# A change to a kernel

A Trainium2 kernel in Tile. Each change is traced through the code before it is run; then its result is given, and at the end why.

## The inputs

From the reference program:

~~~python
D_MODEL = 1024
BATCH = 1
SEQ = 256
DEPTH = 2
GRID_W = 64
CTX_LEN = 256
EPS = 1e-6
N_MOD = 9
MIX_W = D_MODEL
POOL_W = MIX_W // 4
GLA_W = MIX_W // 4
ATT_W = MIX_W // 4
FNET_W = MIX_W - POOL_W - GLA_W - ATT_W
POOL_WINDOWS = (2, 4, 8, 16)
POOL_GW = POOL_W // len(POOL_WINDOWS)
GLA_HEADS = 4
GLA_DV = GLA_W // GLA_HEADS
GLA_DK = GLA_DV // 2
GLA_RANK = 16
GLA_TAU = 16.0
GLA_CHUNK = 64
ATT_HD = 64
ATT_QH = ATT_W // ATT_HD
ATT_KVH = 2
ATT_GROUP = ATT_QH // ATT_KVH
ROPE_FREQS = ATT_HD // 4
ROPE_THETA = 10000.0
Q_BLOCK = 128
FNET_HEADS = 4
FNET_HD = FNET_W // FNET_HEADS
D_FF = 2816
PROJ_SIZES = (POOL_W,
              GLA_HEADS * GLA_DK, GLA_HEADS * GLA_DK, GLA_W, GLA_RANK, GLA_RANK, GLA_W,
              ATT_QH * ATT_HD, ATT_KVH * ATT_HD, ATT_KVH * ATT_HD,
              FNET_W)
D_IN = sum(PROJ_SIZES)
kernel_name = 'hybrid_parallel_group_diffusion_block'
_drawn_inputs = setup_inputs
def setup_inputs(seed: int = 0) -> dict:
    key = jax.random.key(seed)
    ks = jax.random.split(key, 24)
    f32 = jnp.float32
    L, D = DEPTH, D_MODEL
    def nrm(k, shape, s):
        return jax.random.normal(k, shape, f32) * s
    return {
        'x': nrm(ks[0], (BATCH, SEQ, D), 1.0),
        'c': nrm(ks[1], (BATCH, D), 1.0),
        'ctx': nrm(ks[2], (BATCH, CTX_LEN, D), 1.0),
        'c_ctx': nrm(ks[3], (D,), 1.0),
        'w_mod': nrm(ks[4], (L, D, N_MOD * D), 0.5 * D ** -0.5),
        'b_mod': nrm(ks[5], (L, N_MOD * D), 0.01),
        'norm_g': 1.0 + nrm(ks[6], (L, 3, D), 0.02),
        'ffn_wg': nrm(ks[7], (L, 2, D, D_FF), D ** -0.5),
        'ffn_wu': nrm(ks[8], (L, 2, D, D_FF), D ** -0.5),
        'ffn_wd': nrm(ks[9], (L, 2, D_FF, D), D_FF ** -0.5),
        'w_in': nrm(ks[10], (L, D, D_IN), D ** -0.5),
        'w_out': nrm(ks[11], (L, MIX_W, D), MIX_W ** -0.5),
        'pool_w': nrm(ks[12], (L, len(POOL_WINDOWS), POOL_GW, POOL_GW), POOL_GW ** -0.5),
        'pool_scale': 1.0 + nrm(ks[13], (L, POOL_W), 0.1),
        'gla_wa': nrm(ks[14], (L, 2, GLA_RANK, GLA_HEADS * GLA_DK), GLA_RANK ** -0.5),
        'gla_ba': nrm(ks[15], (L, 2, GLA_HEADS * GLA_DK), 0.1),
        'gla_norm': 1.0 + nrm(ks[16], (L, GLA_DV), 0.02),
        'att_qnorm': 1.0 + nrm(ks[17], (L, ATT_HD), 0.02),
        'att_knorm': 1.0 + nrm(ks[18], (L, ATT_HD), 0.02),
        'fnet_w': nrm(ks[19], (L, FNET_W, FNET_W), FNET_W ** -0.5),
        'final_norm': 1.0 + nrm(ks[20], (D,), 0.02),
    }
def setup_inputs(seed=0):
    import zlib
    import numpy as np
    out = dict(_drawn_inputs(seed))
    spreads = {}
    factors = {'b_mod': 4.073,
     'norm_g': 5.725,
     'pool_scale': 2.929,
     'gla_ba': 8.0,
     'gla_norm': 8.0,
     'att_qnorm': 8.0,
     'att_knorm': 8.0,
     'final_norm': 2.955}
    for name, (base, spread) in spreads.items():
        noise = np.random.default_rng([zlib.crc32(name.encode()), seed]).standard_normal(out[name].shape)
        drawn = base * np.exp(spread * noise) if base else spread * noise
        out[name] = __import__('jax').numpy.asarray(drawn.astype(out[name].dtype))
    for name, factor in factors.items():
        out[name] = (out[name] * factor).astype(out[name].dtype)
    return out
~~~

## The kernel

This version passes the check below. Parts that the changes do not touch are left out, as marked.

~~~python
from contextlib import ExitStack
import numpy as np
import concourse.bass as bass
import concourse.tile as tile
from concourse import mybir
from concourse._compat import with_exitstack
F32 = mybir.dt.float32
F32R = mybir.dt.float32r
U8 = mybir.dt.uint8
AF = mybir.ActivationFunctionType
ALU = mybir.AluOpType
AX = mybir.AxisListType
PSUM = bass.MemoryType.PSUM
P = 128
D = 1024
KB = D // P
NL = 256
T = 512
EPS = 1e-6
DFF = 2816
PARTS = ((0, 8), (8, 8), (16, 6))
LEVELS = (64, 32, 16, 8, 4, 2, 1)
CONST_COLS = (("trif", 128), ("trib", 128), ("strf", 128), ("strb", 128), ("hm", 256))
MIXC = sum(n for _, n in CONST_COLS)
def constants():
# ... lines 26 to 33 left out
    mix = np.concatenate([np.asarray(c[n], f64) for n, _ in CONST_COLS], axis=1).astype(np.float32)
    sel = np.zeros((P, 4, P))
    for k in range(4):
        for i in range(32):
            sel[np.arange(4) * 32 + i, k, 32 * k + i] = 1.0
    base = np.concatenate([np.eye(P), sel.reshape(P, 4 * P), np.ones((P, P))], axis=1).astype(np.float32)
    freqs = np.float32(10000.0) ** (-np.arange(16, dtype=np.float32) / np.float32(16))
    tok = np.arange(NL)
    ids = np.stack([(tok // 64).astype(np.float32), (tok % 64).astype(np.float32)], 0)
    d = np.arange(64)
# ... lines 44 to 46 left out
    rope = rope.transpose(2, 0, 1, 3).reshape(P, 256).astype(np.float32)
    n = np.arange(NL)
    an = 2 * np.pi * ((n[:, None] * n[None, :]) % NL) / NL
    sc = 1.0 / np.sqrt(256.0 * 64.0)
    dn = np.concatenate([np.cos(an[:, 0:129]) * sc, np.sin(an[:, 1:128]) * sc], axis=1)
    dn = dn.reshape(2, P, 256).transpose(1, 0, 2).reshape(P, 512)
    m = np.arange(64)
# ... lines 54 to 58 left out
    dft = np.concatenate([dn, dd.reshape(P, 256)], axis=1).astype(np.float32)
    inv = np.zeros((P, 2, NL))
    for blk in range(2):
        for hf in range(2):
            w = (2, 4, 8, 16)[2 * blk + hf]
            lo = np.clip(n - w // 2, 0, NL)
            hi = np.clip(n + w - w // 2, 0, NL)
            inv[64 * hf:64 * hf + 64, blk] = 1.0 / (hi - lo)
    inv = inv.reshape(P, 512).astype(np.float32)
    lm = np.zeros((P, len(LEVELS), P), np.float32)
    for k, s in enumerate(LEVELS):
        lm[:, k] = (p[:, None] // (2 * s) == p[None, :] // (2 * s)) & (p[:, None] // s != p[None, :] // s)
# ... lines 71 to 73 left out
def backbone_kernel(ctx: ExitStack, tc: tile.TileContext, a: dict, out: bass.AP):
    nc = tc.nc
    V, A, TE, SY = nc.vector, nc.scalar, nc.tensor, nc.sync
    cpool = ctx.enter_context(tc.tile_pool(name="cpool", bufs=1))
    wpool = ctx.enter_context(tc.tile_pool(name="wpool", bufs=3))
    npool = ctx.enter_context(tc.tile_pool(name="npool", bufs=1))
    ps = ctx.enter_context(tc.tile_pool(name="ps", bufs=4, space=PSUM))
    uid = [0]
    def nm(s):
        uid[0] += 1
        return f"{s}_{uid[0]}"
    def bank(tag="mm", lab="b"):
        bufs = {"mm": 3, "pa": 2, "sc": 1, "pt": 1, "aux": 1}[tag]
        return ps.tile([P, 512], F32, tag=tag, name=nm(lab), bufs=bufs)
    GQ = nc.gpsimd
    base = cpool.tile([P, 6 * P], F32, name="base")
    ident = base[:, 0:P]
    sel = base[:, P:5 * P].rearrange("p (c q) -> p c q", c=4)
    ones = base[:, 5 * P:6 * P]
    A.dma_start(base[:, 0:P], a["k_base"][:, 0:P])
    mhalf = cpool.tile([P, 8], F32, name="mhalf")
    V.memset(mhalf, -0.5)
    oneb = cpool.tile([P, 1], F32, name="oneb")
    V.memset(oneb, 1.0)
    xT = cpool.tile([P, KB, T], F32, name="xT")
    modT = [cpool.tile([P, 9, KB, 2], F32, name=f"modT{l}") for l in range(2)]
    gsc = [cpool.tile([P, 3, KB, 2], F32, name=f"gsc{l}") for l in range(2)]
    gate = [cpool.tile([P, 2, KB, 2], F32, name=f"gate{l}") for l in range(2)]
    scc = cpool.tile([P, KB, 2], F32, name="scc")
    vt = [cpool.tile([P, P], F32, name=f"vt{i}") for i in range(2)]
    def small_vectors(sp):
        vrow = [sp.tile([P, P], F32, name=f"vrow{l}") for l in range(2)]
        for l in range(2):
            V.memset(vrow[l][96:P, :], 0.0)
        A.dma_start(vrow[0][96:104, :], a["c"].rearrange("o (r q) -> (o r) q", q=P))
        A.dma_start(vrow[0][104:112, :], a["c_ctx"].rearrange("(r q) -> r q", q=P))
        A.dma_start(vrow[0][0:72, :], a["b_mod"][0].rearrange("(r q) -> r q", q=P))
        A.dma_start(vrow[0][72:96, :], a["norm_g"][0].rearrange("g (r q) -> (g r) q", q=P))
        GQ.dma_start(vrow[0][112:120, :], a["final_norm"].rearrange("(r q) -> r q", q=P))
        GQ.dma_start(vrow[1][0:72, :], a["b_mod"][1].rearrange("(r q) -> r q", q=P))
        GQ.dma_start(vrow[1][72:96, :], a["norm_g"][1].rearrange("g (r q) -> (g r) q", q=P))
        GQ.dma_start(vrow[1][96:100, :], a["pool_scale"].rearrange("l (r q) -> (l r) q", q=P))
        GQ.dma_start(base[:, P:], a["k_base"][:, P:])
        for l in range(2):
            pt = bank(("sc", "aux")[l], lab="pt")
            TE.transpose(pt[:, 0:P], vrow[l], ident)
            V.tensor_copy(vt[l], pt[:, 0:P])
        A.activation(scc, vt[0][:, 96:112].rearrange("p (v k) -> p k v", v=2), AF.Silu)
    def load_tokens(sp, tiles):
        n_ = 0
        ss = sp.tile([P, 4], F32, name="ss0")
        junk = sp.tile([P, D], F32, name="junk")
        for s, nmx in ((0, "x"), (1, "ctx")):
            for t in range(2):
                xr = tiles[s][:, t, :]
                SY.dma_start(xr, a[nmx][0, t * P:(t + 1) * P, :])
                A.activation(junk, xr, AF.Square, accum_out=ss[:, 2 * s + t:2 * s + t + 1])
                for hf in range(2):
                    pt = bank(("mm", "pa")[n_ % 2], lab="pt")
                    n_ += 1
                    for k in range(4):
                        TE.transpose(pt[:, k * P:(k + 1) * P], xr[:, (4 * hf + k) * P:(4 * hf + k + 1) * P], ident)
                    c0 = s * NL + t * P
                    V.tensor_copy(xT[:, 4 * hf:4 * hf + 4, c0:c0 + P],
                                  pt.rearrange("p (k q) -> p k q", k=4))
        return ss
    class First:
        def __init__(self, sp):
            self.sp = sp
            self.cp = sp.tile([P, KB, P], F32R, name="cparts")
            V.memset(self.cp.bitcast(F32), 0.0)
            cv = self.cp[:, :, 0:4].rearrange("p k (v h) -> p k v h", h=2)
            A.copy(cv[:, :, :, 0], scc)
            V.tensor_tensor(cv[:, :, :, 1], scc, cv[:, :, :, 0].bitcast(F32), ALU.subtract)
        def load(self, kb):
            raw = rawtile()
            for m in range(2):
                SY.dma_start(raw[:, :, m * P:(m + 1) * P],
                             a["w_mod"][0, :, m * D + kb * P:m * D + (kb + 1) * P].rearrange("(k p) c -> p k c", p=P))
            return raw
        def make(self, kb, raw):
            pm = bank("sc", lab="fm")
            for q in range(2):
                hi = self.sp.tile([P, 4, 256], F32R, tag="mh", name=nm("mh"), bufs=2)
                lo = self.sp.tile([P, 4, 256], F32R, tag="ml", name=nm("ml"), bufs=2)
                A.copy(hi, raw[:, 4 * q:4 * q + 4, :])
                V.tensor_tensor(lo, raw[:, 4 * q:4 * q + 4, :], hi.bitcast(F32), ALU.subtract)
                for k in range(4):
                    cp = self.cp[:, 4 * q + k, :]
                    TE.matmul(pm[:, 0:256], cp, hi[:, k, :], start=(q + k == 0), stop=False)
                    TE.matmul(pm[:, 0:256], cp, lo[:, k, :], start=False, stop=(q == 1 and k == 3))
            mrow = self.sp.tile([4, 256], F32, tag="mrow", name=nm("mrow"), bufs=2)
            A.copy(mrow, pm[0:4, 0:256])
            pt = bank("aux", lab="ft")
            for m in range(2):
                TE.transpose(pt[:, 4 * m:4 * m + 4], mrow[:, m * P:(m + 1) * P], ident[0:4, 0:4])
            msum = self.sp.tile([P, 2, 2], F32, tag="msum", name=nm("msum"), bufs=2)
            V.tensor_reduce(msum.rearrange("p m v -> p (m v)"), pt[:, 0:8].rearrange("p (q h) -> p q h", h=2),
                            axis=AX.X, op=ALU.add)
            bias = vt[0][:, 0:2 * KB].rearrange("p (m k) -> p m k", k=KB)[:, :, kb, None].broadcast_to((P, 2, 2))
            V.tensor_tensor(modT[0][:, 0:2, kb, :], msum, bias, ALU.add)
            V.tensor_scalar(gsc[0][:, 0, kb, :], modT[0][:, 1, kb, :], 1.0, vt[0][:, 72 + kb:73 + kb],
                            op0=ALU.add, op1=ALU.mult)
    ahead = []
    xtra = []
    turn = {"raw": 0, "hi": 0, "y": 0}
    nx = {"raw": 2, "hi": 2}
    def pick(tag, nb, own):
        if own is None:
            turn[tag] += 1
            own = not xtra or turn[tag] % (nb + nx[tag]) < nb
        if own or not xtra:
            return dict(pool=wpool, tag=tag, bufs=nb)
        return dict(pool=xtra[-1], tag="x" + tag, bufs=nx[tag])
    def rawtile(own=None):
        k = pick("raw", 2, own)
        return k.pop("pool").tile([P, 8, 256], F32, name=nm("raw"), **k)
    def wload(src, n, own=None):
        raw = rawtile(own)
        SY.dma_start(raw[:, 0:n, 0:src.shape[1]], src.rearrange("(k p) c -> p k c", p=P))
        return raw
    def wtiles(own=None):
        k = pick("hi", 3, own)
        pool, tag = k.pop("pool"), k.pop("tag")
        return (pool.tile([P, 8, P], F32R, tag=tag, name=nm("hi"), **k),
                pool.tile([P, 8, P], F32R, tag=tag + "l", name=nm("lo"), **k))
    def wsplit(raw, n, c0, own=None, pin=False):
        hi, lo = wtiles(own)
        i0 = A.copy(hi[:, 0:n, :], raw[:, 0:n, c0:c0 + P])
        i1 = V.tensor_tensor(lo[:, 0:n, :], raw[:, 0:n, c0:c0 + P], hi[:, 0:n, :].bitcast(F32), ALU.subtract)
        if pin:
            tc.keep_in_program_order(i0)
            tc.keep_in_program_order(i1)
        return hi, lo
    def ffn_raw(l, i, kind, f2, own=None):
        w = a["ffn_wg" if kind == "g" else "ffn_wu"][l, i]
        return wload(w[:, f2 * 256:f2 * 256 + 256], KB, own)
    def ffn_first(l, i):
        raws = {(k, 0): ffn_raw(l, i, k, 0, True) for k in ("g", "u")}
        return raws, {(k, f): wsplit(raws[k, 0], KB, f * P, True) for k, f in (("g", 0), ("u", 0), ("g", 1))}
    def mix_first(l):
        wi = a["w_in"][l]
        raw_r = wload(wi[:, 768:800], KB, True)
        raw_qk = wload(wi[:, 256:512], KB, True)
        rw = wtiles(True)[0]
        A.copy(rw[:, :, 0:32], raw_r[:, :, 0:32])
        V.tensor_tensor(rw[:, :, 32:64], raw_r[:, :, 0:32], rw[:, :, 0:32].bitcast(F32), ALU.subtract)
        return rw, [wsplit(raw_qk, KB, c, True) for c in (0, P)]
    def mm3(o, whl, ahl, kbs, n, tok0=0, first=True, last=True, k0=0):
        wh, wl = whl
        ah, al = ahl
        for q, kb in enumerate(kbs):
            st = first and q == 0
            sp_ = last and q == len(kbs) - 1
            mh = ah[:, k0 + kb, tok0:tok0 + n]
            TE.matmul(o, wh[:, kb, :], mh, start=st, stop=False)
            TE.matmul(o, wh[:, kb, :], al[:, k0 + kb, tok0:tok0 + n], start=False, stop=False)
            TE.matmul(o, wl[:, kb, :], mh, start=False, stop=sp_)
    def mod_finish(l, m0, m1, nv=2):
        for m in range(m0, m1):
            if m in (1, 4, 7):
                g = m // 3
                V.scalar_tensor_tensor(gsc[l][:, g, :, 0:nv], modT[l][:, m, :, 0:nv], 1.0,
                                       vt[l][:, 72 + 8 * g:80 + 8 * g, None].broadcast_to((P, KB, nv)),
                                       op0=ALU.add, op1=ALU.mult)
            if m in (2, 8):
                V.tensor_scalar_mul(gate[l][:, m // 6, :, 0:nv], modT[l][:, m, :, 0:nv], 0.5)
    class Mods:
        def __init__(self, pool, l, m0, m1):
            self.pool, self.l, self.m0, self.m1 = pool, l, m0, m1
            self.red = pool.tile([P, 9, 2, 32], F32, tag=f"red{m0}", name=nm("red"))
            self.steps = self._steps()
        def nvec(self, m):
            return 1 if self.l == 1 and m >= 5 else 2
        def _steps(self):
            l = self.l
            for m in range(self.m0, self.m1):
                nv = self.nvec(m)
                acc = [self.pool.tile([P, D], F32, tag=f"acc{v}", name=nm("acc")) for v in range(nv)]
                for kb in range(KB):
                    wm = self.pool.tile([P, D], F32, tag="wmb", name=nm("wmb"), bufs=2)
                    SY.dma_start(wm, a["w_mod"][l, kb * P:(kb + 1) * P, m * D:(m + 1) * D])
                    for v in range(nv):
                        if kb == 0:
                            ins = V.tensor_scalar_mul(acc[v], wm, scc[:, kb, v:v + 1])
                        else:
                            ins = V.scalar_tensor_tensor(acc[v], wm, scc[:, kb, v:v + 1], acc[v],
                                                         op0=ALU.mult, op1=ALU.add)
                        if v == 0:
# ... lines 263 to 265 left out
                for v in range(nv):
                    tr = self.pool.tile([P, D], F32, tag="tr", name=nm("tr"))
                    V.transpose(tr, acc[v])
                    V.tensor_reduce(self.red[:, m, v, :], tr.rearrange("p (b j) -> p b j", j=32),
                                    axis=AX.X, op=ALU.add)
                yield
            groups = [(self.m0, self.m1, self.nvec(self.m0))]
            for g0, g1, nv in groups:
                pt = bank(("sc", "pt", "aux")[uid[0] % 3], lab="pt")
                n = (g1 - g0) * nv * KB
                for m in range(g0, g1):
                    for c in range(4):
                        o = (m - g0) * nv * KB
                        TE.matmul(pt[:, o:o + nv * KB],
                                  sel[:, c, :],
                                  self.red[:, m, 0:nv].rearrange("p v (k c) -> p v k c", c=4)[:, :, :, c],
                                  start=(c == 0), stop=(c == 3))
                V.tensor_tensor(modT[l][:, g0:g1, :, 0:nv],
                                pt[:, 0:n].rearrange("p (m v k) -> p m k v", v=nv, k=KB),
                                vt[l][:, g0 * KB:g1 * KB].rearrange("p (m k) -> p m k", k=KB)[:, :, :, None]
                                .broadcast_to((P, g1 - g0, KB, nv)), ALU.add)
                mod_finish(l, g0, g1, nv)
            yield
        def run(self, n=1):
            for _ in range(n):
                if next(self.steps, "end") == "end":
                    return False
            return True
    def rsqrt(out, ps, tmp, scale):
        n = out.shape[-1]
        V.tensor_scalar(tmp, ps, scale, EPS, op0=ALU.mult, op1=ALU.add)
        nc.gpsimd.tensor_tensor(out, tmp, mhalf[:, 0:n], ALU.pow)
    class Stats:
        def __init__(self, S):
            self.S, self.n = S, len(S) * NL
            self.acc = npool.tile([P, T], F32, tag="ssacc", name=nm("ssacc"))
            self.sq = None
            self.pb = {}
            self.rr = {}
        def add(self, kb, s=None):
            c = slice(0, self.n) if s is None else slice(s * NL, (s + 1) * NL)
            if kb == 0:
                A.activation(self.acc[:, c], xT[:, kb, c], AF.Square)
                return
            if kb < KB - 1:
                sq = npool.tile([P, T], F32, tag="sq", name=nm("sq"))
# ... lines 312 to 314 left out
            if self.sq is None:
                self.sq = npool.tile([P, T], F32, tag="sqz", name=nm("sqz"))
            A.activation(self.sq[:, c], xT[:, kb, c], AF.Square)
        def fin(self, s, bc=True):
            pt = bank("sc", lab="ss")
            for k in range(2):
                c = slice((2 * s + k) * P, (2 * s + k + 1) * P)
                TE.matmul(pt[:, k:k + 1], self.acc[:, c], ones[:, 0:1], start=True, stop=False)
                TE.matmul(pt[:, k:k + 1], self.sq[:, c], ones[:, 0:1], start=False, stop=True)
            self.spread(s, pt[:, 0:2], bc)
        def spread(self, s, ss, bc=True, pb=None):
            ms = npool.tile([P, 2], F32, tag="ms", name=nm("ms"), bufs=2)
            rr = npool.tile([P, 2], F32, tag="rr", name=nm("rr"), bufs=2)
            rsqrt(rr, ss, ms, 1.0 / D)
            self.rr[s] = rr
            if not bc:
                return
            dg = npool.tile([P, 2, P], F32, tag="dg", name=nm("dg"))
            for k in range(2):
                V.tensor_scalar_mul(dg[:, k, :], ident, rr[:, k:k + 1])
            pb = bank(("pt", "aux")[s], lab="pb")[:, 0:NL] if pb is None else pb[:, s * NL:(s + 1) * NL]
            TE.matmul(pb, ones, dg.rearrange("p t q -> p (t q)"), start=True, stop=True)
            self.pb[s] = pb
    def adaln_kb(st, l, g, msh, xhl, s, kb):
        xh, xl = xhl
        c = slice(s * NL, (s + 1) * NL)
        tt = npool.tile([P, NL], F32, tag="tt", name=nm("tt"), bufs=3)
        V.scalar_tensor_tensor(tt, xT[:, kb, c], gsc[l][:, g, kb, s:s + 1], st.pb[s],
                               op0=ALU.mult, op1=ALU.mult)
        sh = modT[l][:, msh, kb, s:s + 1]
        A.activation(xh[:, kb, c], tt, AF.Identity, bias=sh)
        V.scalar_tensor_tensor(xl[:, kb, c], tt, sh, xh[:, kb, c].bitcast(F32), op0=ALU.add, op1=ALU.subtract)
    def xtiles():
        return tuple(npool.tile([P, KB, T], F32R, tag=x, name=nm(x)) for x in ("xh", "xl"))
    def adaln(st, l, g, msh):
        xhl = xtiles()
        for s in st.S:
            for kb in range(KB):
                adaln_kb(st, l, g, msh, xhl, s, kb)
        return xhl
    def residual(o, m, gt, s):
        c = slice(s * NL, (s + 1) * NL)
        V.scalar_tensor_tensor(xT[:, m, c], o[:, c], gt[:, m, s:s + 1], xT[:, m, c], op0=ALU.mult, op1=ALU.add)
    def down(m_raw, nk, order, yhl, gt, S, new, bg=(), nxt=None, done=lambda m: None):
        n = len(S) * NL
        for mp in range(0, KB, 2):
            last = mp == KB - 2 and new is not None
            rd = m_raw(mp, False if last else None)
            if not last:
                for j in range(2):
# ... lines 365 to 367 left out
                    for s in S:
                        residual(po, m, gt, s)
                    if new is not None:
                        new.add(m)
                        done(m)
                    for f in bg:
                        f()
                continue
            ws = [wsplit(rd, nk, j * P, False) for j in range(2)]
            if nxt:
                ahead.append(nxt())
            pos = [bank(("mm", "pa")[j], lab="po") for j in range(2)]
            for s in S:
                for j in range(2):
                    mm3(pos[j][:, s * NL:(s + 1) * NL], ws[j], yhl, order, NL, tok0=s * NL)
                    residual(pos[j], mp + j, gt, s)
                    new.add(mp + j, s)
                    done(mp + j)
                new.fin(s, bc=new.bc)
    def group_kb(outs, ahl, kb, c):
        ah, al = ahl
        for o, (wh, wl) in outs:
            TE.matmul(o[:, c], wh[:, kb, :], ah[:, kb, c], start=(kb == 0), stop=False)
            TE.matmul(o[:, c], wh[:, kb, :], al[:, kb, c], start=False, stop=False)
            TE.matmul(o[:, c], wl[:, kb, :], ah[:, kb, c], start=False, stop=(kb == KB - 1))
    def group(outs, ahl, S):
        for s in S:
            for kb in range(KB):
                group_kb(outs, ahl, kb, slice(s * NL, (s + 1) * NL))
    def half_ffn(l, i, S, st, mods_at=None, done=None, nxt=None):
        n = len(S) * NL
        new = None
        if st is not None:
            xhl = adaln(st, l, 2 * i, 6 * i)
        with tc.tile_pool(name=nm("ffn"), bufs=2) as fp:
            xtra.append(fp)
            raws, pre, early = {}, {}, {}
            boot = st is None
            if ahead:
                raws, first3 = ahead.pop()
            def chunk(kind, f, own=None):
                if (kind, f) in early:
                    return early.pop((kind, f))
                key = kind, f // 2
                if key not in raws:
                    raws[key] = ffn_raw(l, i, kind, f // 2, own)
                return wsplit(raws[key], KB, (f % 2) * P, own, pin=own is False or boot and f < 2)
            def pbank(kind):
                return bank("mm" if kind == "g" else "pa", lab="p" + kind)
            def hidden():
                return (fp.tile([P, 8, T], F32R, tag="hh", name=nm("hh"), bufs=1),
                        fp.tile([P, 8, T], F32R, tag="hl", name=nm("hl"), bufs=1))
            if st is None:
                xt = [fp.tile([P, 2, D], F32, tag=x, name=nm("xt"), bufs=1) for x in ("hh", "hl")]
                with tc.tile_pool(name="start", bufs=1) as sp:
                    small_vectors(sp)
                    ss = load_tokens(sp, xt)
                    st = Stats(S)
                    pb = bank("pt", lab="pb")
                    for s in S:
                        st.spread(s, ss[:, 2 * s:2 * s + 2], pb=pb)
                    xhl = xtiles()
                    first = First(sp)
                    raw = first.load(0)
                    first.make(0, raw)
                    for key in (("g", 0), ("u", 0), ("g", 1), ("u", 1), ("g", 2)):
                        pre[key] = (pbank(key[0]), chunk(*key))
                    for kb in range(KB):
                        for s in S:
                            adaln_kb(st, l, 0, 0, xhl, s, kb)
                        if kb + 1 < KB:
                            first.make(kb + 1, first.load(kb + 1))
                        group_kb(pre.values(), xhl, kb, slice(0, n))
            else:
                for key in (("g", 0), ("u", 0), ("g", 1)):
                    pre[key] = (pbank(key[0]), first3[key])
                group(pre.values(), xhl, S)
                for key in (("u", 1), ("g", 2)):
                    early[key] = chunk(*key, own=False)
                raws["u", 1] = ffn_raw(l, i, "u", 1, False)
                turn.update(hi=-1, raw=-1)
            mp_ = tc.tile_pool(name=nm("mods"), bufs=1)
            bga, bgb, flush = mods_at(mp_.__enter__()) if mods_at else ((), (), lambda: None)
            for f0, nf in PARTS:
                hh, hl = hidden()
                for j in range(nf):
                    pb = {}
                    for kind in ("g", "u"):
                        key = kind, f0 + j
                        if key in pre:
                            pb[kind] = pre[key][0]
                        else:
                            pb[kind] = pbank(kind)
                            mm3(pb[kind][:, 0:n], chunk(*key), xhl, range(KB), n)
                    sg = fp.tile([P, T], F32, tag="sg", name=nm("sg"))
                    hf = fp.tile([P, T], F32, tag="hf", name=nm("hf"))
                    A.activation(sg[:, 0:n], pb["g"][:, 0:n], AF.Silu)
                    V.tensor_tensor(hf[:, 0:n], pb["u"][:, 0:n], sg[:, 0:n], ALU.mult)
                    A.copy(hh[:, j, 0:n], hf[:, 0:n])
                    V.tensor_tensor(hl[:, j, 0:n], hf[:, 0:n], hh[:, j, 0:n].bitcast(F32), ALU.subtract)
                    for b in bga:
                        b()
                if f0 + nf == DFF // P:
                    new = Stats(S)
                    new.bc = done is None
                    flush()
                def rdn(mp, own):
                    return wload(a["ffn_wd"][l, i][f0 * P:(f0 + nf) * P, mp * P:(mp + 2) * P], nf, own)
                down(rdn, nf, range(nf), (hh, hl), gate[l][:, i], S, new, bgb, nxt, done or (lambda m: None))
            if mods_at:
                mp_.__exit__(None, None, None)
            xtra.pop()
        return new
    def mixer(l, st):
        co = l == 0
        NQ = T if co else NL
        S = (0, 1) if co else (0,)
        TL = (0, 1, 2, 3) if co else (0, 1)
        NT = len(TL)
# ... lines 487 to 489 left out
        def pool_(name):
            return ms.enter_context(tc.tile_pool(name=nm(name), bufs=1))
        fp, pp, ap_, gp = pool_("fnet"), pool_("pool"), pool_("att"), pool_("gp")
        mix = gp.tile([P, MIXC], F32, name=nm("mix"))
        SY.dma_start(mix, a["k_mix"])
# ... lines 495 to 498 left out
        lm = gp.tile([P, len(LEVELS) * P], U8, name=nm("lm"))
        lf = gp.tile([P, 2, T], F32, tag="E", name=nm("lf"), bufs=2)
        lfv = lf.rearrange("p a b -> p (a b)")[:, 0:len(LEVELS) * P]
        SY.dma_start(lfv, a["k_lm"])
        V.tensor_copy(lm, lfv)
        rows = gp.tile([P, 3, 64], F32, name=nm("rows"))
        for k, nme in enumerate(("gla_norm", "att_qnorm", "att_knorm")):
            SY.dma_start(rows[:, k, :], a[nme][l][None, :].broadcast_to((P, 64)))
        rT = gp.tile([65, T], F32, tag="E", name=nm("rT"), bufs=2)
        waug = gp.tile([65, 256], F32, name=nm("waug"))
# ... lines 509 to 513 left out
        SY.dma_start(waug[64:65, :], a["gla_ba"][l:l + 1].rearrange("o d c -> o (d c)"))
        def proj_fm(raw, c0, dst_cb, n=T):
            o = bank(lab="pfm")
            mm3(o[:, 0:n], wsplit(raw, KB, c0), xhl, range(KB), n)
            dst_cb(o)
        def proj_tm(raw, dst_cb, tiles):
            ws = []
            for j in range(2):
                hi, lo = wtiles()
                hi = hi.rearrange("p k c -> p (k c)").rearrange("p (k c) -> p k c", c=256)
                lo = lo.rearrange("p k c -> p (k c)").rearrange("p (k c) -> p k c", c=256)
                A.copy(hi, raw[:, 4 * j:4 * j + 4, :])
                V.tensor_tensor(lo, raw[:, 4 * j:4 * j + 4, :], hi.bitcast(F32), ALU.subtract)
                ws.append((hi, lo))
            for t in tiles:
                o = bank(lab="ptm")
                oo = o[:, 0:256]
                ts = slice(t * P, (t + 1) * P)
                for kb in range(KB):
                    wh, wl = ws[kb // 4]
                    k = kb % 4
                    TE.matmul(oo, xh[:, kb, ts], wh[:, k, :], start=(kb == 0), stop=False)
                    TE.matmul(oo, xh[:, kb, ts], wl[:, k, :], start=False, stop=False)
                    TE.matmul(oo, xl[:, kb, ts], wh[:, k, :], start=False, stop=(kb == KB - 1))
                dst_cb(t, o)
                yield
        qk = gp.tile([P, 2, T], F32, name=nm("qk"))
# ... lines 541 to 544 left out
        for s in (0, 1):
            c = slice(s * NL, (s + 1) * NL)
            for kb in range(KB):
                if kb:
                    TE.matmul(pr_[0:32, c], rw[:, kb, 0:32], xl[:, kb, c], start=False, stop=False)
                TE.matmul(pr_[0:64, c], rw[:, kb, 0:64], xh[:, kb, c], start=(kb == 0), stop=(kb == KB - 1))
                if not kb:
                    TE.matmul(pr_[0:32, c], rw[:, kb, 0:32], xl[:, kb, c], start=False, stop=False)
                group_kb(pre, xhl, kb, c)
        A.copy(rT[0:64, :], pr_[0:64, :])
        A.mul(q_[:, 0:NQ], pre[0][0][:, 0:NQ], 32.0 ** -0.5)
        A.copy(k_, pre[1][0])
        gt = []
        for t2 in range(2):
            pz = bank("pa", lab="pz")
            for k in range(2):
                t = 2 * t2 + k
                TE.matmul(pz[:, k * 256:k * 256 + 256], rT[:, t * P:(t + 1) * P], waug, start=True, stop=True)
            e = gp.tile([P, 2, 256], F32, tag="AT", name=nm("e"), bufs=4)
            ef = e.rearrange("p t c -> p (t c)")
# ... lines 565 to 569 left out
        def gtile(t, d):
            return gt[t // 2][:, t % 2, d * P:(d + 1) * P]
        bfb = gp.tile([P, 2, T], F32, name=nm("bfb"))
# ... lines 573 to 578 left out
        dec = gp.tile([P, 2, 4], F32, name=nm("dec"))
# ... lines 580 to 584 left out
        ktm = gp.tile([P, 4, P], F32, tag="og", name=nm("ktm"))
        A.copy(ktm.rearrange("p t c -> p (t c)"), pk)
        ORD = ((2, 3, 0), (3, 2, 1))
        Sst = [[None] * 3 for _ in range(2)]
        kxs = []
        for d in range(2):
# ... lines 591 to 594 left out
            kx = gp.tile([P, 3, P], F32, tag="kx", name=nm("kx"), bufs=2)
# ... lines 596 to 599 left out
        v_ = gp.tile([P, 4, 256], F32, name=nm("v"))
        def states(d):
            for k, t in enumerate(ORD[d]):
                pu = bank(lab="pus")
                TE.matmul(pu[:, 0:256], kxs[d][:, k], v_[:, t, :], start=True, stop=True)
                sn = gp.tile([P, 256], F32, tag=f"S{d}{k}", name=nm("S"))
                V.tensor_tensor(sn, pu[:, 0:256], cm["hm"], ALU.mult)
                if k:
                    V.scalar_tensor_tensor(sn, Sst[d][k - 1], dec[:, d, t:t + 1], sn, op0=ALU.mult, op1=ALU.add)
                Sst[d][k] = sn
        rope = ap_.tile([P, 2, 2, 64], F32, name=nm("rope"))
        SY.dma_start(rope.rearrange("p a t d -> p (a t d)"), a["k_rope"])
        vK = ap_.tile([P, 4, P], F32, name=nm("vK"))
        xqk = ap_.tile([P, 4, 6, 64], F32, name=nm("xqk"))
        qkT = ap_.tile([P, 3, T], F32, name=nm("qkT"))
        msq = ap_.tile([P, 4, 2, 6], F32, name=nm("msq"))
        def prep(t, o, h0, nh):
            x = xqk[:, t, h0:h0 + nh]
            ov = o[:, 0:nh * 64].rearrange("p (h d) -> p h d", d=64)
            sq = ap_.tile([P, 4, 64], F32, tag="t1", name=nm("sq"), bufs=2)[:, 0:nh]
# ... lines 620 to 630 left out
            if t < 2:
                t1 = ap_.tile([P, 4, 64], F32, tag="t1", name=nm("t1"), bufs=2)[:, 0:nh]
# ... lines 633 to 647 left out
        def kv_cb(t, o):
            prep(t, o, 4, 2)
            A.copy(vK[:, t, :], o[:, P:256])
        AT = {}
        def scores(kt, qt, merge):
            for h in range(4):
                pa = bank("pa", lab="pa")
                hp = slice(32 * h, 32 * h + 32)
                for t in TL:
                    c = slice(t * P, (t + 1) * P)
                    TE.matmul(pa[:, c], kt[hp, c], qt[hp, c], start=True, stop=True, tile_position=(32 * h, 0))
                merge(h, pa)
                yield
        def level_operands(li):
            s = LEVELS[li]
            E = gp.tile([P, 2, T], F32, tag="E", name=nm("E"), bufs=2)
            qt, kt = E[:, 0], E[:, 1]
            def vw(x):
                return x[:, 0:NQ].rearrange("p (b h s) -> p b h s", h=2, s=s)
            nb = NQ // (2 * s)
            F, B, Q, K = vw(bf), vw(bb), vw(qt), vw(kt)
# ... lines 669 to 682 left out
        def levels():
            for h in range(4):
                AT[h] = gp.tile([P, 4, P], F32, tag="AT", name=nm("AT"), bufs=4)
# ... lines 686 to 696 left out
        mg = gp.tile([P, 4, 2, 4], F32, name=nm("mg"))
        def outputs():
            qe = gp.tile([P, 2, T], F32, tag="E", name=nm("qe"), bufs=2)
# ... lines 700 to 703 left out
            for t in TL:
# ... lines 705 to 712 left out
                if t % 2:
                    sq = ap_.tile([P, 4, 64], F32, tag="t1", name=nm("sq"), bufs=2)
                else:
                    sq = gp.tile([P, 4, 64], F32, tag="kx", name=nm("sq"), bufs=2)
# ... lines 717 to 724 left out
        def unit(t, h):
# ... lines 726 to 732 left out
            mx = ap_.tile([P, 4], F32, tag="mx", name=nm("mx"), bufs=4)
            V.tensor_reduce(mx[:, 0:1], sc[:, 0:nn], axis=AX.X, op=ALU.max)
            V.tensor_scalar_mul(mx[:, 1:2], mx[:, 0:1], -0.125)
            pr = ap_.tile([P, T], F32, tag="pr", name=nm("pr"), bufs=3)
# ... lines 737 to 741 left out
            pT = ap_.tile([P, T], F32, tag="pT", name=nm("pT"), bufs=2)
# ... lines 743 to 748 left out
        def run(g):
            for _ in g:
                pass
        def drive(*streams):
            st_ = [[0, n, g] for g, n in streams]
            while st_:
                e = min(st_, key=lambda e: (e[0] + 0.5) / e[1])
                e[0] += 1
                if next(e[2], "end") == "end":
                    st_.remove(e)
# ... lines 759 to 761 left out
        def att_units():
            for t in TL:
                for h in range(4):
                    unit(t, h)
                    if yhl and later:
                        k = later.pop(0)
                        to_fm(yatt[:, k], 4, k)
                    yield
                later.append(t)
        PADW = 272
        up = pp.tile([P, 2, 2, PADW], F32, name=nm("up"))
        u_ = fp.tile([P, 4, 256], F32, name=nm("u"))
        og_ = []
        def dense():
# ... lines 776 to 779 left out
            og = gp.tile([P, 4, 256], F32, tag="og", name=nm("og"))
# ... lines 781 to 796 left out
        def ysplit_tiles():
            if not yhl:
                yhl.extend(npool.tile([P, KB, T], F32R, tag=x, name=nm("y")) for x in ("xh", "xl"))
            return yhl
        def to_fm(src, blk0, t):
            yh, yl = ysplit_tiles()
            turn["y"] += 1
            pt = bank(("aux", "sc", "pt")[turn["y"] % 3], lab="pty")
            c = slice(t * P, (t + 1) * P)
            for j in range(2):
                TE.transpose(pt[:, j * P:(j + 1) * P], src[:, j * P:(j + 1) * P], ident)
            pv = pt[:, 0:256].rearrange("p (j q) -> p j q", j=2)
            A.copy(yh[:, blk0:blk0 + 2, c], pv)
            V.tensor_tensor(yl[:, blk0:blk0 + 2, c], pv, yh[:, blk0:blk0 + 2, c].bitcast(F32), ALU.subtract)
        def ysplit(blk, src, c=slice(0, NQ)):
            yh, yl = ysplit_tiles()
            A.copy(yh[:, blk, c], src)
            V.tensor_tensor(yl[:, blk, c], src, yh[:, blk, c].bitcast(F32), ALU.subtract)
        def pool():
            inv = pp.tile([P, 2, NL], F32, name=nm("inv"))
            SY.dma_start(inv.rearrange("p a c -> p (a c)"), a["k_inv"])
            pw = pp.tile([P, 2, P], F32, name=nm("pw"))
# ... lines 819 to 822 left out
            Z = slice(0, len(S))
            lo_, hi_, al_ = slice(0, 64), slice(64, P), slice(0, P)
            for j in range(2):
                sa = pp.tile([P, 2, PADW], F32, tag="sa", name=nm("sa"))
                sb = pp.tile([P, 2, PADW], F32, tag="sb", name=nm("sb"))
                def addsh(o, i, pr, r0, r1, d0, d1):
                    V.tensor_tensor(o[pr, Z, r0:r1], i[pr, Z, r0 + d0:r1 + d0], i[pr, Z, r0 + d1:r1 + d1], ALU.add)
# ... lines 830 to 836 left out
                ml = pp.tile([P, 2, NL], F32, tag="ml", name=nm("ml"))
# ... lines 838 to 849 left out
        def fnet():
            dn = fp.tile([P, 2, 256], F32, name=nm("dn"))
            SY.dma_start(dn.rearrange("p t c -> p (t c)"), a["k_dft"][:, 0:512])
            df = fp.tile([P, 2, 512], F32, tag="ab", name=nm("df"))
# ... lines 854 to 857 left out
            wz = fp.tile([P, 2, 2, 256], F32, name=nm("wz"))
# ... lines 859 to 864 left out
            ab = fp.tile([P, 2, 2, 256], F32, tag="ab", name=nm("ab"))
            for s in S:
# ... lines 867 to 873 left out
                for m in range(2):
# ... lines 875 to 879 left out
                    y2 = fp.tile([P, 127], F32, tag="y2", name=nm("y2"))
                    yy = fp.tile([P, NL], F32, tag="yy", name=nm("yy"))
# ... lines 882 to 895 left out
        with tc.tile_pool(name=nm("wout"), bufs=1) as xp:
# ... lines 897 to 902 left out
        def at(pool):
            q = [Mods(pool, *j) for j in jobs]
            def f(n):
                acc = [0.0]
                def g():
                    acc[0] += n
                    while acc[0] >= 1:
                        acc[0] -= 1
                        while q and not q[0].run():
                            q.pop(0)
                return g
            return [f(ra)], [f(rb)], f(1000)
# ... lines 915 to 921 left out
    def finish(m):
        V.tensor_scalar_mul(xT[:, m, NL:T], xT[:, m, 0:NL], vt[0][:, 112 + m:113 + m])
        for t in range(2):
            key = t, m // 4
            if key not in fin:
                fin[key] = bank((("pt", "aux"), ("mm", "pa"))[m // 4][t], lab="pt")
            if m != 4:
                for k in (4, 5) if m == 5 else (m,):
                    TE.transpose(fin[key][:, k % 4 * P:k % 4 * P + P], xT[:, k, NL + t * P:NL + (t + 1) * P], ident)
    st = half_ffn(1, 1, (0,), st, done=finish)
    with tc.tile_pool(name="fin", bufs=1) as fp:
        for hf in range(2):
            for t in range(2):
                o = fp.tile([P, 512], F32, name=nm("o"))
# ... lines 936 to 940 left out
_INS = ['x', 'c', 'ctx', 'c_ctx', 'w_mod', 'b_mod', 'norm_g', 'ffn_wg', 'ffn_wu', 'ffn_wd', 'w_in', 'w_out',
        'pool_w', 'pool_scale', 'gla_wa', 'gla_ba', 'gla_norm', 'att_qnorm', 'att_knorm', 'fnet_w', 'final_norm']
_OUTS = [((1, 256, 1024), 'float32')]
def kernel(**inputs):
# ... lines 945 to 950 left out
    for name, v in feed.items():
        arrays[f"in_{name}_dram"] = v
        args[name] = nc.dram_tensor(f"in_{name}_dram", v.shape, mybir.dt.from_np(v.dtype), kind="ExternalInput").ap()
    outs = [nc.dram_tensor(f"out_{i}_dram", shape, mybir.dt.from_np(np.dtype(dt)), kind="ExternalOutput").ap()
# ... lines 955 to 960 left out
~~~

## The check

Each version is built for the chip and then run in the instruction-level simulator with its race detector on. The run must end, and the outputs must be finite and agree with the reference within bounds. A version can fail by a data race, a semaphore race, a deadlock, NaN or inf, wrong values, a read of memory that it has not written, or a refusal by the build. The simulator fills memory that was never written with NaN and refuses most reads of bytes that still belong to an earlier tile. Tile gives a tile its slot at its first write; tiles of one tag take their slots in the order in which the code first writes them, while other ready work may be reordered; a deadlock over slots is found when the kernel is built.

## Change 1, to the kernel above

~~~diff
--- before.py
+++ after.py
@@ -101,15 +101,20 @@
     gate = [cpool.tile([P, 2, KB, 2], F32, name=f"gate{l}") for l in range(2)]
     scc = cpool.tile([P, KB, 2], F32, name="scc")
     vt = [cpool.tile([P, P], F32, name=f"vt{i}") for i in range(2)]
+    def conditioning(sp):
+        crow = sp.tile([16, P], F32, name="crow")
+        A.dma_start(crow[0:8, :], a["c"].rearrange("o (r q) -> (o r) q", q=P))
+        A.dma_start(crow[8:16, :], a["c_ctx"].rearrange("(r q) -> r q", q=P))
+        pt = bank("aux", lab="pt")
+        TE.transpose(pt[:, 0:16], crow, ident[0:16, 0:16])
+        A.activation(scc, pt[:, 0:16].rearrange("p (v k) -> p k v", v=2), AF.Silu)
     def small_vectors(sp):
         vrow = [sp.tile([P, P], F32, name=f"vrow{l}") for l in range(2)]
         for l in range(2):
             V.memset(vrow[l][96:P, :], 0.0)
-        A.dma_start(vrow[0][96:104, :], a["c"].rearrange("o (r q) -> (o r) q", q=P))
-        A.dma_start(vrow[0][104:112, :], a["c_ctx"].rearrange("(r q) -> r q", q=P))
         A.dma_start(vrow[0][0:72, :], a["b_mod"][0].rearrange("(r q) -> r q", q=P))
         A.dma_start(vrow[0][72:96, :], a["norm_g"][0].rearrange("g (r q) -> (g r) q", q=P))
-        GQ.dma_start(vrow[0][112:120, :], a["final_norm"].rearrange("(r q) -> r q", q=P))
+        A.dma_start(vrow[0][112:120, :], a["final_norm"].rearrange("(r q) -> r q", q=P))
         GQ.dma_start(vrow[1][0:72, :], a["b_mod"][1].rearrange("(r q) -> r q", q=P))
         GQ.dma_start(vrow[1][72:96, :], a["norm_g"][1].rearrange("g (r q) -> (g r) q", q=P))
         GQ.dma_start(vrow[1][96:100, :], a["pool_scale"].rearrange("l (r q) -> (l r) q", q=P))
@@ -118,14 +123,13 @@
             pt = bank(("sc", "aux")[l], lab="pt")
             TE.transpose(pt[:, 0:P], vrow[l], ident)
             V.tensor_copy(vt[l], pt[:, 0:P])
-        A.activation(scc, vt[0][:, 96:112].rearrange("p (v k) -> p k v", v=2), AF.Silu)
     def load_tokens(sp, tiles):
         n_ = 0
         ss = sp.tile([P, 4], F32, name="ss0")
         junk = sp.tile([P, D], F32, name="junk")
         for s, nmx in ((0, "x"), (1, "ctx")):
             for t in range(2):
-                xr = tiles[s][:, t, :]
+                xr = tiles[:, 2 * s + t, :]
                 SY.dma_start(xr, a[nmx][0, t * P:(t + 1) * P, :])
                 A.activation(junk, xr, AF.Square, accum_out=ss[:, 2 * s + t:2 * s + t + 1])
                 for hf in range(2):
@@ -138,21 +142,23 @@
                                   pt.rearrange("p (k q) -> p k q", k=4))
         return ss
     class First:
-        def __init__(self, sp):
-            self.sp = sp
+        def __init__(self, sp, raws):
+            self.sp, self.raws = sp, raws
             self.cp = sp.tile([P, KB, P], F32R, name="cparts")
             V.memset(self.cp.bitcast(F32), 0.0)
             cv = self.cp[:, :, 0:4].rearrange("p k (v h) -> p k v h", h=2)
             A.copy(cv[:, :, :, 0], scc)
             V.tensor_tensor(cv[:, :, :, 1], scc, cv[:, :, :, 0].bitcast(F32), ALU.subtract)
         def load(self, kb):
-            raw = rawtile()
+            raw = self.raws[kb // 2 % 2][:, kb % 2]
             for m in range(2):
                 SY.dma_start(raw[:, :, m * P:(m + 1) * P],
                              a["w_mod"][0, :, m * D + kb * P:m * D + (kb + 1) * P].rearrange("(k p) c -> p k c", p=P))
             return raw
         def make(self, kb, raw):
-            pm = bank("sc", lab="fm")
+            if kb % 2 == 0:
+                self.fm = bank("sc", lab="fm")
+            pm = self.fm[:, kb % 2 * 256:kb % 2 * 256 + 256]
             for q in range(2):
                 hi = self.sp.tile([P, 4, 256], F32R, tag="mh", name=nm("mh"), bufs=2)
                 lo = self.sp.tile([P, 4, 256], F32R, tag="ml", name=nm("ml"), bufs=2)
@@ -160,10 +166,10 @@
                 V.tensor_tensor(lo, raw[:, 4 * q:4 * q + 4, :], hi.bitcast(F32), ALU.subtract)
                 for k in range(4):
                     cp = self.cp[:, 4 * q + k, :]
-                    TE.matmul(pm[:, 0:256], cp, hi[:, k, :], start=(q + k == 0), stop=False)
-                    TE.matmul(pm[:, 0:256], cp, lo[:, k, :], start=False, stop=(q == 1 and k == 3))
+                    TE.matmul(pm, cp, hi[:, k, :], start=(q + k == 0), stop=False)
+                    TE.matmul(pm, cp, lo[:, k, :], start=False, stop=(q == 1 and k == 3))
             mrow = self.sp.tile([4, 256], F32, tag="mrow", name=nm("mrow"), bufs=2)
-            A.copy(mrow, pm[0:4, 0:256])
+            A.copy(mrow, pm[0:4, :])
             pt = bank("aux", lab="ft")
             for m in range(2):
                 TE.transpose(pt[:, 4 * m:4 * m + 4], mrow[:, m * P:(m + 1) * P], ident[0:4, 0:4])
@@ -273,13 +279,10 @@
             for g0, g1, nv in groups:
                 pt = bank(("sc", "pt", "aux")[uid[0] % 3], lab="pt")
                 n = (g1 - g0) * nv * KB
-                for m in range(g0, g1):
-                    for c in range(4):
-                        o = (m - g0) * nv * KB
-                        TE.matmul(pt[:, o:o + nv * KB],
-                                  sel[:, c, :],
-                                  self.red[:, m, 0:nv].rearrange("p v (k c) -> p v k c", c=4)[:, :, :, c],
-                                  start=(c == 0), stop=(c == 3))
+                for c in range(4):
+                    TE.matmul(pt[:, 0:n], sel[:, c, :],
+                              self.red[:, g0:g1, 0:nv].rearrange("p m v (k c) -> p m v k c", c=4)[:, :, :, :, c],
+                              start=(c == 0), stop=(c == 3))
                 V.tensor_tensor(modT[l][:, g0:g1, :, 0:nv],
                                 pt[:, 0:n].rearrange("p (m v k) -> p m k v", v=nv, k=KB),
                                 vt[l][:, g0 * KB:g1 * KB].rearrange("p (m k) -> p m k", k=KB)[:, :, :, None]
@@ -329,11 +332,9 @@
             self.rr[s] = rr
             if not bc:
                 return
-            dg = npool.tile([P, 2, P], F32, tag="dg", name=nm("dg"))
+            pb = bank(("pt", "aux")[s], lab="pb")[:, 0:NL] if pb is None else pb[:, s * NL:(s + 1) * NL]
             for k in range(2):
-                V.tensor_scalar_mul(dg[:, k, :], ident, rr[:, k:k + 1])
-            pb = bank(("pt", "aux")[s], lab="pb")[:, 0:NL] if pb is None else pb[:, s * NL:(s + 1) * NL]
-            TE.matmul(pb, ones, dg.rearrange("p t q -> p (t q)"), start=True, stop=True)
+                TE.matmul(pb[:, k * P:(k + 1) * P], rr[:, k:k + 1].broadcast_to((P, P)), ident, start=True, stop=True)
             self.pb[s] = pb
     def adaln_kb(st, l, g, msh, xhl, s, kb):
         xh, xl = xhl
@@ -418,25 +419,31 @@
                 return (fp.tile([P, 8, T], F32R, tag="hh", name=nm("hh"), bufs=1),
                         fp.tile([P, 8, T], F32R, tag="hl", name=nm("hl"), bufs=1))
             if st is None:
-                xt = [fp.tile([P, 2, D], F32, tag=x, name=nm("xt"), bufs=1) for x in ("hh", "hl")]
+                big = [fp.tile([P, 4 * D], F32, tag=x, name=nm("big"), bufs=1) for x in ("hh", "hl")]
                 with tc.tile_pool(name="start", bufs=1) as sp:
+                    conditioning(sp)
                     small_vectors(sp)
-                    ss = load_tokens(sp, xt)
+                    first = First(sp, [x.rearrange("p (b k c) -> p b k c", b=2, c=256) for x in (big[1], big[0])])
+                    raw = [first.load(0)]
+                    ss = load_tokens(sp, big[0].rearrange("p (t c) -> p t c", c=D))
+                    first.make(0, raw[0])
                     st = Stats(S)
                     pb = bank("pt", lab="pb")
                     for s in S:
                         st.spread(s, ss[:, 2 * s:2 * s + 2], pb=pb)
                     xhl = xtiles()
-                    first = First(sp)
-                    raw = first.load(0)
-                    first.make(0, raw)
-                    for key in (("g", 0), ("u", 0), ("g", 1), ("u", 1), ("g", 2)):
+                    for key in (("g", 0), ("g", 1), ("u", 0), ("u", 1), ("g", 2)):
                         pre[key] = (pbank(key[0]), chunk(*key))
+                        if key in (("g", 1), ("u", 1), ("g", 2)):
+                            raw.append(first.load(len(raw)))
+                    first.make(1, raw[1])
                     for kb in range(KB):
                         for s in S:
                             adaln_kb(st, l, 0, 0, xhl, s, kb)
-                        if kb + 1 < KB:
-                            first.make(kb + 1, first.load(kb + 1))
+                        if kb + 2 < KB:
+                            if len(raw) < KB:
+                                raw.append(first.load(len(raw)))
+                            first.make(kb + 2, raw[kb + 2])
                         group_kb(pre.values(), xhl, kb, slice(0, n))
             else:
                 for key in (("g", 0), ("u", 0), ("g", 1)):
~~~

### Trace

1. The hunks, in order.
 - `conditioning` is new: `crow` [16,128] in `start`, an `aux` bank, and `scc` written from PSUM.
 - `small_vectors`: rows 96:112 of `vrow[0]` lose their two DMAs, `final_norm` moves to the A queue, and the old `scc` line is gone.
 - `load_tokens` takes one view, `tiles[:, 2 * s + t, :]`.
 - `First`: raw buffers are halves of the `hh`/`hl` tiles, and one `sc` bank serves two kb.
 - `Mods`: 4 matmuls over `pt[:, 0:n]` replace 4 per m.
 - `spread`: `dg` and its matmul are replaced by two with a broadcast stationary operand.
 - Boot part of `half_ffn`: `big` tiles, `First` and `load(0)` come before the tokens, key order changes, and loads run ahead.

2. Conditioning. The DMAs fill `crow[0:8]` and `crow[8:16]`, which is all 16 rows. `TE.transpose(pt[:, 0:16], crow, ident[0:16, 0:16])` has K=16 and gives [128,16]. `ident` is `base[:, 0:P]`, loaded by the first A DMA. Column v*8+k is read as `p k v` into `scc` [P,8,2], so v=0 is c and v=1 is c_ctx, as with the old rows 96:104 and 104:112. PSUM is read by ScalarE, which is legal. The values agree.

3. Does `vrow[0]` have unwritten rows now? `V.memset(vrow[l][96:P, :], 0.0)` covers 96:128, and DMAs write 0:72, 72:96 and 112:120. Rows 96:112 are zeros. The printed readers of `vt[0]` use columns 0:96 and 112:120; the only reader of 96:112 was the removed `scc` line. The memset and the `final_norm` DMA overlap, and Tile orders that write after write. Closed.

4. `big` views. Each is [P,4096] F32, 16384 bytes, equal to [8,512] F32R under the same tag, so the slot does not grow. `"p (b k c)"` with b=2, c=256 gives k=8: 2·8·256=4096. The token view is 4 rows of 1024, with indices 2s+t = 0,1,2,3. `First` receives `(big[1], big[0])`, so `kb // 2 % 2` sends kb 0,1 to `big[1]`, 2,3 to `big[0]`, 4,5 to `big[1]`, and 6,7 to `big[0]`.

5. Does a load overwrite bytes still needed? By hand:
 - `load(0)` writes `big[1]` half 0; the tokens fill `big[0]`; `make(0)` reads raw 0.
 - Keys in order: after (g,1), `load(1)`; after (u,1), `load(2)` into tokens 0 and 1; after (g,2), `load(3)` into tokens 2 and 3. All token squares and transposes are earlier in the code, so Tile sees write after read on one tile.
 - `make(1)` precedes the loop. kb=0: `load(4)` reuses raw 0's half, already made; then `make(2)`. kb=1: `load(5)` reuses raw 1's half after `make(1)`; then `make(3)`. kb=2: `load(6)` after `make(2)`. kb=3: `load(7)` after `make(3)`; then `make(5)`. kb=4 and kb=5 load nothing, since `len(raw)` is 8, and make 6 and 7. kb=6 and kb=7 make nothing.
 Every overwrite follows its last reader in the code. `hidden()` first writes `hh`/`hl` later still, after `make(7)`.

6. Does `adaln_kb` at kb see `modT[0][:, 0:2, kb, :]`? kb=0 needs `make(0)`, and kb=1 needs `make(1)`, both before the loop. kb=2 needs the `make(2)` issued at trip 0, and kb=7 the `make(7)` of trip 5. `make(0)` reads `vt[0]`, written by `small_vectors` above it, and `cparts`, built from `scc` in the constructor. Closed.

7. The shared `fm` bank. kb=0 accumulates 16 matmuls into columns 0:256, and kb=1 into 256:512 of the same bank. The start of kb=1 clears the written bits of the whole bank. Could that damage kb=0? The PSUM page of the Trainium skill says a first matmul clears bits, not data, and group 0 ended (q=1, k=3) before group 1 starts; nothing adds to columns 0:256 afterwards. TensorE completes matmuls in program order, so the groups do not interleave. `A.copy(mrow, pm[0:4, :])` of kb=0 against kb=1's writes is a same-bank pair inside one tile, which Tile serializes. No data is lost.

8. Slot cycles. `sc` has one buffer: `vrow[0]`'s bank, then fm(0,1), fm(2,3), and so on. Between `make(0)` and `make(1)` come `spread`, which is given `pb` from `pt`, and the chunks, which use `mm` and `pa`. Nothing asks for `sc` there. `aux` goes to `conditioning`, `vrow[1]`, then each `ft`, each finished before the next. `pt` holds pb throughout the loop with no second request. The five pre banks are 3 `mm` and 2 `pa`, requested after the token banks.

9. Raw and hi turns. First no longer calls `rawtile`, so the counter shifts. Five chunks take hi turns 1..5: wpool, wpool, x, x, wpool, which fits 3 and 2. Raw turns: (g,0) wpool, (u,0) x, (g,1) x, (u,1) wpool, (g,2) wpool, (u,2) x. Each slot comes round after four allocations, when the old pair is split: turn 5 replaces (g,0), turn 7 replaces (g,1) after (g,3). The pinned splits are pinned in code order, which is the order of these slots.

10. Does the changed `uid` move Mods to a harmful bank? `uid[0] % 3` may pick differently among `sc`, `pt`, `aux`. Mods run from `mods_at` inside `half_ffn`, after the adaln that reads `st.pb`, and before `new.fin`, which follows `flush`. No printed tile in those three tags spans that place.

11. Mods matmul. The moving operand is [p,m,v,k] with steps 64, 32, 4: three free dimensions. n is at most 9·2·8=144. Flattened order is m, v, k, the layout the reader uses, `"p (m v k)"`. The sum over c is one group, starting at c=0 and stopping at c=3. The bytes of `red` read for each m are the same `0:nv` for the group as before. Parts of `_steps` are left out, but the `red` writes are printed.

12. `spread`. out[i,j] = sum over p of rr[p,k]·ident[p,j] = rr[j,k], for all i. The old ones·diag product gave rr[j,k] too. The stationary operand has a column step of 0 over 128 columns, fp32, from SBUF; dim 0 still steps one row, as the skill's SBUF page requires. `rr` is written by gpsimd `pow` before it, and Tile adds the wait. Each k writes its own 128 columns, and starting k=1 clears only bits of a finished k=0 group. `rr` has two buffers for s=0,1.

13. Space: `crow` adds 512 bytes per partition, and `dg` removes 1024. No total is needed.

14. Weighing. No step leaves a fault. The riskiest new access is the DMA of later weights into the token tile, closed by `raw.append(first.load(len(raw)))` standing after every token read, and by `make(kb + 2, ...)` following each reuse. A residual risk is the builder's view of the zero-step stationary operand. The forecast is a pass.

Verdict before the run: it passes the check (chance of passing: 88 in 100).

### Result

The version passed the check.

## Why change 1 passed

A near version read memory that it had not written, or went out of bounds:

~~~text
RuntimeError: Attempt to read data for sbuf tensor vt0_81 (id: 17) accessed memory that's uninitialized
~~~

From that version to this one:

~~~diff
--- before.py
+++ after.py
@@ -423,9 +423,9 @@
                 with tc.tile_pool(name="start", bufs=1) as sp:
                     conditioning(sp)
+                    small_vectors(sp)
                     first = First(sp, [x.rearrange("p (b k c) -> p b k c", b=2, c=256) for x in (big[1], big[0])])
                     raw = [first.load(0)]
                     ss = load_tokens(sp, big[0].rearrange("p (t c) -> p t c", c=D))
                     first.make(0, raw[0])
-                    small_vectors(sp)
                     st = Stats(S)
                     pb = bank("pt", lab="pb")
~~~

The easiest place to break is the order of the boot calls. `first.make(0, raw[0])` now runs before the statistics and the loop, and `make` reads `vt[0]` twice: the `bias` from `vt[0][:, 0:2 * KB]` and the scalar `vt[0][:, 72 + kb:73 + kb]`. The only printed writer of `vt[0]` is `V.tensor_copy(vt[l], pt[:, 0:P])` inside `small_vectors`. In this version `small_vectors(sp)` stands directly after `conditioning(sp)`, ahead of the `First` constructor and of `make(0, raw[0])`, so the write precedes both reads in the traced code and Tile can order them.

The near version differs only in that line: it called `small_vectors(sp)` after `first.make(0, raw[0])`. Its message names `vt0_81` as uninitialized, which matches `vt[0]`; the first reader is likely `make(0)`'s bias add. The rule comes from the check's statement and the message: a version can fail by a read of bytes that were not yet written, and a write later in the code does not help an earlier read.

`scc` no longer depends on `vt[0]`, since `conditioning` makes it from `crow`. That is why the constructor could run without `small_vectors`, while `make` could not. In the kernel before the change, `small_vectors(sp)` also came first.

The trace in hindsight. The forecast was right. Step 6 decided it: it names `vt[0]` as read by `make(0)` and `small_vectors` above it as the writer, which is the dependence that the near version's run broke. The recount agrees: four loads are issued before the loop and `load(4)` to `load(7)` in trips 0 to 3; `make(7)` falls in trip 5; 16384 bytes for each `big` tile; n at most 144. The pass settles the doubt left in step 14: the builder accepts the zero-step stationary operand, and the simulator gives values within bounds. How the chip treats that operand was not run. Step 11 rests partly on left-out lines of `_steps`, and step 3 on the printed readers of `vt[0]` only.

To carry over. When setup calls are reordered to start work earlier, list every tile that the moved-up call reads, here `vt[0]` in `make`, and check that the call writing it stands above it in the code.
